# A change to a kernel

A Trainium2 kernel in Tile. Each change is traced through the code before it is run; then its result is given, and at the end why.

## The inputs

From the reference program:

~~~python
D_MODEL = 1024
BATCH = 1
SEQ = 256
DEPTH = 2
DEC_BATCH = 8
DEC_SEQ = 8
PAST_LEN = 256
PAGE_SIZE = 128
D_MIX = D_MODEL
HEAD_DIM = 64
D_ATT = (3 * D_MIX) // 8
D_REC = (3 * D_MIX) // 8
D_CONV = D_MIX - D_ATT - D_REC
N_HEADS_ATT = D_ATT // HEAD_DIM
N_HEADS_REC = D_REC // HEAD_DIM
DILATED_BRANCHES = ((128, 1), (512, 4), (2048, 16))
WIN_MAX = max(w for w, _ in DILATED_BRANCHES)
ROPE_THETA = 10000.0
CONV_WIDTH = 3
D_FF = -(-8 * D_MODEL // (3 * 256)) * 256
D_IN_PROJ = 3 * D_ATT + 4 * D_REC + 3 * D_CONV
Q_BLOCK = 128
REC_CHUNK = 64
NORM_EPS = 1e-6
kernel_name = 'hymba_dilated_hgrn2_shortconv_step'
_drawn_inputs = setup_inputs
def setup_inputs(seed: int = 0) -> dict:
    key = jax.random.key(seed)
    ks = jax.random.split(key, 20)
    wbuf = min(WIN_MAX, PAST_LEN)
    f32 = jnp.float32
    nrm = lambda k, s: jax.random.normal(k, s, f32)
    return {
        'x_prompt': nrm(ks[0], (BATCH, SEQ, D_MODEL)),
        'x_sample': nrm(ks[1], (DEC_BATCH, DEC_SEQ, D_MODEL)),
        'cache_k': nrm(ks[2], (DEPTH, DEC_BATCH, wbuf, N_HEADS_ATT, HEAD_DIM)),
        'cache_v': nrm(ks[3], (DEPTH, DEC_BATCH, wbuf, N_HEADS_ATT, HEAD_DIM)),
        'state_hgrn': 0.5 * nrm(ks[4], (DEPTH, DEC_BATCH, N_HEADS_REC, HEAD_DIM, HEAD_DIM)),
        'state_conv': nrm(ks[5], (DEPTH, DEC_BATCH, CONV_WIDTH - 1, D_CONV)),
        'c_prompt': nrm(ks[6], (BATCH, D_MODEL)),
        'c_sample': nrm(ks[7], (DEC_BATCH, D_MODEL)),
        'w_ada': 0.5 * D_MODEL ** -0.5 * nrm(ks[8], (DEPTH, D_MODEL, 6 * D_MODEL)),
        'b_ada': 0.01 * nrm(ks[9], (DEPTH, 6 * D_MODEL)),
        'w_in': D_MODEL ** -0.5 * nrm(ks[10], (DEPTH, D_MODEL, D_IN_PROJ)),
        'conv_w': CONV_WIDTH ** -0.5 * nrm(ks[11], (DEPTH, CONV_WIDTH, D_CONV)),
        'conv_b': 0.01 * nrm(ks[12], (DEPTH, D_CONV)),
        'hgrn_lb_logits': 0.5 * nrm(ks[13], (DEPTH, D_REC)),
        'hgrn_norm_w': 1.0 + 0.01 * nrm(ks[14], (DEPTH, D_REC)),
        'w_out': D_MIX ** -0.5 * nrm(ks[15], (DEPTH, D_MIX, D_MODEL)),
        'w_ffn_in': D_MODEL ** -0.5 * nrm(ks[16], (DEPTH, D_MODEL, 2 * D_FF)),
        'w_ffn_out': D_FF ** -0.5 * nrm(ks[17], (DEPTH, D_FF, D_MODEL)),
        'final_norm_w': 1.0 + 0.01 * nrm(ks[18], (D_MODEL,)),
    }
def setup_inputs(seed=0):
    import zlib
    import numpy as np
    out = dict(_drawn_inputs(seed))
    spreads = {}
    factors = {}
    for name, (base, spread) in spreads.items():
        noise = np.random.default_rng([zlib.crc32(name.encode()), seed]).standard_normal(out[name].shape)
        drawn = base * np.exp(spread * noise) if base else spread * noise
        out[name] = jnp.asarray(drawn.astype(out[name].dtype))
    for name, factor in factors.items():
        out[name] = (out[name] * factor).astype(out[name].dtype)
    return out
~~~

## The kernel

This version passes the check below. Parts that the changes do not touch are left out, as marked.

~~~python
from contextlib import ExitStack
import numpy as np
import concourse.bass as bass
import concourse.tile as tile
from concourse import mybir
from concourse._compat import with_exitstack
FT = mybir.dt.float32
FR = mybir.dt.float32r
I32 = mybir.dt.int32
AF = mybir.ActivationFunctionType
OP = mybir.AluOpType
AX = mybir.AxisListType
DEPTH, DM, SEQ, NB, DS, PAST = 2, 1024, 256, 8, 8, 256
NS = NB * DS
T = SEQ + NS
KT = DM // 128
HD = 64
DA = 384
DC = 256
NP = 3
DFF = 2816
KF = DFF // 128
DIN = 3 * DA + 4 * DA + 3 * DC
EPS = 1e-6
LEVELS = 7
RING, WSP = 7, 4
SLOT = 1024
QA, KA, VA, QR, FRG, IR, GR, BC, CC, XC = 0, 3, 6, 9, 12, 15, 18, 21, 23, 25
WIN_TILES = [t + i for t, n in ((FRG, 3), (QR, 3), (IR, 3), (KA, 3), (QA, 3), (GR, 3), (VA, 3), (CC, 2), (XC, 2), (BC, 2))
             for i in range(n)]
WFO_PARTS = ((0, 6), (6, 5), (11, 6), (17, 5))
START = {0: 0, 1: 0, 2: 0, 3: 1, 4: 1, 5: 2}
FILL = (2, 6)
ADA_UNITS = [(0, 2), (0, 4), (0, 3), (0, 5), (1, 1), (1, 0), (1, 2), (1, 4), (1, 3), (1, 5)]
# ... lines 35 to 37 left out
    def ada(n):
        for _ in range(n):
            plan.append(next(units))
# ... lines 41 to 65 left out
def trunk(ctx, tc, A):
    nc = tc.nc
    PS = bass.MemoryType.PSUM
    pinned = set()
    class Engine:
        def __init__(self, name):
            self.name, self.engine = name, getattr(nc, name)
        def __getattr__(self, op):
            f = getattr(self.engine, op)
            def call(*args, **kw):
                r = f(*args, **kw)
                if self.name in pinned:
                    tc.keep_in_program_order(r)
                return r
            return call
    V, S, G, P, D = (Engine(n) for n in ("vector", "scalar", "gpsimd", "tensor", "sync"))
    consts = ctx.enter_context(tc.tile_pool(name="consts", bufs=1))
    ring = ctx.enter_context(tc.tile_pool(name="ring", bufs=RING))
    wsp = ctx.enter_context(tc.tile_pool(name="wsp", bufs=WSP))
    work = ctx.enter_context(tc.tile_pool(name="work", bufs=2))
    psum = ctx.enter_context(tc.tile_pool(name="psum", bufs=1, space=PS))
    def ps_mm():
        return psum.tile([128, 512], FT, name="mm", tag="mm", bufs=3)
    def ps_s(shape):
        return psum.tile(list(shape), FT, name="s", tag="s", bufs=2)
    def bank_s():
        return ps_s([128, 512])
    def ps_t(shape):
        return psum.tile(list(shape), FT, name="t", tag="t", bufs=2)
    def ps_a(shape):
        return psum.tile(list(shape), FT, name="a", tag="a", bufs=1)
    def tmp(n=T):
        t = work.tile([128, T], FT, name="tmp", tag="tmp", bufs=5)
        return t[:, :n]
    def slot(e):
        kind, l, i = e
        if kind == "wfo":
            k0, n = WFO_PARTS[i % 4]
            o = 128 * (i // 4 * KF + k0)
            return A["wfo"][l, 128 * o:128 * (o + 128 * n)].rearrange("(p n) -> p n", p=128), 128 * n
        return A[{"ada": "wada", "ada0": "wada0"}.get(kind, kind)][l, i], SLOT
# ... lines 107 to 109 left out
    mh = consts.tile([128, KT, T], FR, name="mh")
    ml = consts.tile([128, KT, T], FR, name="ml")
    spare = [("win", 0, 4), ("win", 0, 5)]
    def split():
# ... lines 114 to 121 left out
        else:
            hi = wsp.tile([128, SLOT], FR, name="whi")
            lo = wsp.tile([128, SLOT], FR, name="wlo")
# ... lines 125 to 128 left out
        def low():
            V.tensor_tensor(lo[:, :n], raw[:, :n], hi[:, :n], op=OP.subtract)
            state["freed"] += 1
        return low
    def pump():
        while True:
            did = False
            i = state["load"]
            if i < len(items) and (i - state["freed"] < RING or items[i] in early_raw):
# ... lines 138 to 141 left out
                else:
                    raws[i] = ring.tile([128, SLOT], FT, name="raw")
# ... lines 144 to 156 left out
    def next_kind():
        return items[state["take"]][0] if state["take"] < len(items) else None
    def take_raw():
        pump()
        i = state["take"]
        state["take"] += 1
        return items[i], raws.pop(i)
    def free_raw(e):
        if e != ("ada0", 1, 0):
            state["freed"] += 1
        pump()
    def take(kind):
        for end in run_ada():
            end()()
        pump()
        i = state["take"]
        assert items[i][0] == kind, (items[i], kind)
        state["take"] += 1
        return ready.pop(i)
    def free(n=1):
        state["out"] -= n
        pump()
    sides, rate = [], [3]
    def tick(n=1):
        for _ in range(n):
            while sides:
                try:
                    next(sides[0])
                    break
                except StopIteration:
                    sides.pop(0)
    def finish_sides():
        while sides:
            tick()
    cT = consts.tile([128, KT, 32], FT, name="cT")
    x = consts.tile([128, KT, T], FT, name="x")
    C = {}
    def split_cols(t, cols):
        c = 0
        for name, n in cols:
            C[name] = t[:, c:c + n]
            c += n
    early_cols = [("ident", 128), ("fold", 36), ("fold0", 18), ("bada", DEPTH * 48), ("logits", 2 * NP)]
    early = consts.tile([128, sum(n for _, n in early_cols)], FT, name="early")
# ... lines 201 to 204 left out
    sil = consts.tile([128, KT, 32], FT, name="sil")
    mod = [consts.tile([128, 48, 9], FT, name=f"mod{l}") for l in range(DEPTH)]
    ada_ps = {}
    def ada_step():
# ... lines 209 to 221 left out
        def copy():
            sb = tmp(256)
            S.activation(sb, ps, AF.Copy)
            return lambda: end(sb)
        def end(sb):
# ... lines 227 to 237 left out
            for l, t0, j0, j1, one in groups:
                n = 2 * (j1 - j0)
                bb = bada[:, l, t0:t0 + n, None].to_broadcast([128, n, 9])
                V.scalar_tensor_tensor(mod[l][:, t0:t0 + n, :], pt[:, 2 * j0:2 * j1], one, bb, op0=OP.add, op1=OP.add)
        return copy
    def run_ada(n=99):
        ends = []
        while n and next_kind() in ("ada", "ada0"):
            end = ada_step()
            if end:
                ends.append(end)
            n -= 1
        return ends
    ones = consts.tile([128, 128], FT, name="ones")
    V.memset(ones, 1.0)
    bones = consts.tile([128, 128], FT, name="bones")
# ... lines 254 to 256 left out
    eps = consts.tile([128, 1], FT, name="eps")
    V.memset(eps, EPS)
    junk = consts.tile([128, 1], FT, name="junk")
    def cut(hl, n):
        hi, lo = hl
        return [(hi[:, 128 * k:128 * k + 128], lo[:, 128 * k:128 * k + 128]) for k in range(n)]
    def mm3(out, w, xs, start, stop):
        (whi, wlo), (xhi, xlo) = w, xs
        P.matmul(out, whi, xhi, start=start, stop=False)
        P.matmul(out, whi, xlo, start=False, stop=False)
        P.matmul(out, wlo, xhi, start=False, stop=stop)
    def mtile(kind, xs, order=None, bank=None, last=False):
        pieces = cut(take(kind), KT)
        ps = (bank or ps_mm)()
        for i, k in enumerate(order or range(KT)):
            mm3(ps[:, :T], pieces[k], xs[k], i == 0, i == KT - 1)
            if i % rate[0] == rate[0] - 1:
                tick()
        if not last:
            free()
        return ps
    def take3(kind):
        return [cut(take(kind), KT) for _ in range(3)]
# ... lines 280 to 293 left out
    def start(rb):
        banks = [ps_mm, ps_mm, ps_mm, lambda: ps_s([128, 512]), lambda: ps_s([128, 512]), lambda: ps_t([128, 512])]
        group, new, fill = [], [], []
        for b in range(4):
# ... lines 298 to 345 left out
    def hilo(hi, lo, src):
        S.activation(hi, src, AF.Copy)
        V.tensor_tensor(lo, src, hi, op=OP.subtract)
    sums = {}
    def add_square(k):
        if k == 0:
            sums["acc"] = work.tile([128, T], FT, name="sqacc", bufs=1)
            S.activation(sums["acc"], x[:, 0], AF.Square)
        elif k < KT - 1:
            sq = tmp()
            S.activation(sq, x[:, k], AF.Square)
            G.tensor_tensor(sums["acc"], sums["acc"], sq, op=OP.add)
        else:
            table(AF.Abs_reciprocal_sqrt, x[:, KT - 2, 0:1])
            sums["last"] = tmp()
            S.activation(sums["last"], x[:, k], AF.Square)
    def inv_rms(y, ps, width):
        S.activation(y, ps, AF.Abs_reciprocal_sqrt, bias=eps, scale=1.0 / width)
        t = tmp()
        V.scalar_tensor_tensor(t, ps, EPS * width, y, op0=OP.add, op1=OP.mult)
        V.scalar_tensor_tensor(t, t, -0.5 / width, y, op0=OP.mult, op1=OP.mult)
        V.scalar_tensor_tensor(y, t, 1.5, y, op0=OP.add, op1=OP.mult)
    def table(func, dep):
        S.activation(junk, dep, func)
    def per_seq(l, t):
        return mod[l][:, t, 1:9, None].to_broadcast([128, NB, DS])
    def seqs(ap):
        return ap.rearrange("p (b t) -> p b t", b=NB)
    hh = consts.tile([128, KT, T], FR, name="hh")
    hl = consts.tile([128, KT, T], FR, name="hl")
    h = [(hh[:, k], hl[:, k]) for k in range(KT)]
    class Modulation:
        def __init__(self, l, rb, sh, sc):
            self.l, self.rb, self.sh, self.sc, self.ts = l, rb, sh, sc, {}
        def scaled(self, k):
            self.ts[k] = tmp(SEQ)
            V.scalar_tensor_tensor(self.ts[k], x[:, k, :SEQ], mod[self.l][:, self.sc + k, 0:1], self.rb[:, :SEQ],
                                   op0=OP.mult, op1=OP.mult)
        def high(self, k):
            S.activation(hh[:, k, :SEQ], self.ts[k], AF.Identity, bias=mod[self.l][:, self.sh + k, 0:1], scale=1.0)
        def low(self, k):
            V.scalar_tensor_tensor(hl[:, k, :SEQ], self.ts[k], mod[self.l][:, self.sh + k, 0:1], hh[:, k, :SEQ],
                                   op0=OP.add, op1=OP.subtract)
        def us_seq(self, E, src, part, k0, k1, op):
            E.tensor_tensor(us_all[:, k0:k1].rearrange("p k (b t) -> p k b t", b=NB),
                            src[:, k0:k1].rearrange("p k (b t) -> p k b t", b=NB),
                            mod[self.l][:, part + k0:part + k1, 1:9, None].to_broadcast([128, k1 - k0, NB, DS]), op=op)
        def us_scale(self, E, k0, k1, first=False):
            self.us_seq(E, x[:, :, SEQ:] if first else us_all, self.sc, k0, k1, OP.mult)
        def us_shift(self, E, k0, k1):
            self.us_seq(E, us_all, self.sh, k0, k1, OP.add)
        def us_norm(self, E, k0, k1, first=True):
            E.tensor_tensor(us_all[:, k0:k1], x[:, k0:k1, SEQ:] if first else us_all[:, k0:k1],
                            self.rb[:, None, SEQ:].to_broadcast([128, k1 - k0, NS]), op=OP.mult)
        def us_high(self, k0, k1):
            S.activation(hh[:, k0:k1, SEQ:], us_all[:, k0:k1], AF.Copy)
        def us_low(self, k0, k1):
            V.tensor_tensor(hl[:, k0:k1, SEQ:], us_all[:, k0:k1], hh[:, k0:k1, SEQ:], op=OP.subtract)
    us_all = consts.tile([128, KT, NS], FT, name="us_all")
    def norm(finish, l=None, sh=None, sc=None, kind=None):
# ... lines 406 to 415 left out
        m.rb = work.tile([128, T], FT, name="rstd", bufs=1)
        inv_rms(m.rb, ps, DM)
        if kind:
            ends += run_ada(FILL[1])
            pinned.remove("tensor")
            m.us_norm(V, 0, 2, first=False)
            m.scaled(0)
            m.high(0)
            m.us_shift(V, 0, 2)
            m.us_high(0, 2)
            m.scaled(1)
            m.low(0)
            m.us_low(0, 2)
            m.high(1)
            m.low(1)
            m.us_norm(G, 2, KT, first=False)
            m.us_shift(G, 2, KT)
            folds = [end() for end in ends]
        free()
        pinned.clear()
        if not kind:
            return m.rb
        def before(k):
            if k > 1:
                m.scaled(k)
                m.high(k)
                if k == 2:
                    m.us_high(2, KT)
                m.low(k)
                if k == 2:
                    m.us_low(2, KT)
            if k == 1:
                for done in folds:
                    done()
            if k == KT - 1:
                table(AF.Silu if kind == "wfi" else AF.Sigmoid, hl[:, k, 0:1].bitcast(FT))
        return group, before
    def residual(l, g, m, ps):
        t = work.tile([128, NS], FT, name="rt")
        V.tensor_tensor(seqs(t), seqs(ps[:, SEQ:T]), per_seq(l, g + m), op=OP.mult)
        V.scalar_tensor_tensor(x[:, m, :SEQ], ps[:, :SEQ], mod[l][:, g + m, 0:1], x[:, m, :SEQ],
                               op0=OP.mult, op1=OP.add)
        V.tensor_tensor(x[:, m, SEQ:], x[:, m, SEQ:], t, op=OP.add)
        add_square(m)
    def begin():
        D.dma_start(cT, A["cT"])
        for i in (0, 4):
            D.dma_start(x[:, i:i + 4], A["xT"][:, i:i + 4])
        D.dma_start(early, A["early"])
        pump()
        S.activation(sil, cT, AF.Silu)
        ps = ps_t([128, T])
        acc = work.tile([128, T], FT, name="sqacc", bufs=1)
        for k in range(KT):
            sq = tmp() if k else acc
            S.activation(sq, x[:, k], AF.Square)
            if 0 < k < KT - 1:
                V.tensor_tensor(acc, acc, sq, op=OP.add)
        P.matmul(ps, ones, acc, start=True, stop=False)
        P.matmul(ps, ones, sq, start=False, stop=True)
        rb = work.tile([128, T], FT, name="rstd", bufs=1)
        inv_rms(rb, ps, DM)
        return rb
    late_cols = [("cos", T), ("sin", T), ("Bp", 384), ("Bs", PAST + 32), ("bmask", NB), ("sel", 64),
                 ("convw", DEPTH * 8), ("normw", DEPTH * NP), ("fnw", KT)]
    late = consts.tile([128, sum(n for _, n in late_cols)], FT, name="late")
    masks = consts.tile([128, LEVELS, 64], I32, name="masks")
    split_cols(late, late_cols)
    cos, sin, Bp, Bs, bmask, fnw = (C[n] for n in ("cos", "sin", "Bp", "Bs", "bmask", "fnw"))
    sel = C["sel"].rearrange("p (h c) -> p h c", h=2)
    convw = C["convw"].rearrange("p (l j i) -> p l j i", l=DEPTH, j=2)
    normw = C["normw"].rearrange("p (l c) -> p l c", l=DEPTH)
    AT = consts.tile([128, 2, 2, NP, 128], FT, name="AT")
    G.memset(AT, 0.0)
    ATs = consts.tile([128, NP, 64], FT, name="ATs")
    G.memset(ATs, 0.0)
    Qbd = consts.tile([128, NP, NB, 32], FT, name="Qbd")
    G.memset(Qbd, 0.0)
    lb = consts.tile([128, DEPTH, NP], FT, name="lb")
    lbc = consts.tile([128, DEPTH, NP], FT, name="lbc")
    def lower_bounds():
        mx = consts.tile([128, NP], FT, name="lmx")
        sm = consts.tile([128, 2, NP], FT, name="lsm")
        V.tensor_tensor(mx, logits[:, 0], logits[:, 1], op=OP.max)
        V.tensor_tensor(sm, logits, mx[:, None, :].to_broadcast([128, 2, NP]), op=OP.subtract)
        S.activation(sm, sm, AF.Exp)
        V.tensor_tensor(mx, sm[:, 0], sm[:, 1], op=OP.add)
        V.reciprocal(mx, mx)
        V.tensor_tensor(sm, sm, mx[:, None, :].to_broadcast([128, 2, NP]), op=OP.mult)
        V.tensor_tensor(mx, sm[:, 0], sm[:, 1], op=OP.add)
        V.tensor_tensor(lb[:, 0], sm[:, 0], sm[:, 0], op=OP.subtract)
        V.tensor_tensor(lb[:, 1], mx, sm[:, 0], op=OP.subtract)
        V.tensor_scalar(lbc, lb, -1.0, 1.0, op0=OP.mult, op1=OP.add)
    def heads(hp):
        return slice(64 * hp, 64 * hp + 64)
    def block_diagonal(q):
        for p in range(NP):
            for hp in range(2):
                G.tensor_copy(Qbd[heads(hp), p, :, 8 * hp:8 * hp + 8], seqs(q[heads(hp), p, SEQ:]))
    def hgrn(l, mp, q, f, kk, iv, ivs, s0, o, active, done):
        def level(i, Qt, Kt, sample):
            E, O = ps_s([128, 2, NP, 64]), ps_s([128, 2, NP, 64])
            for cp in range(2):
                for p in range(NP):
                    for par in range(2):
                        c = 64 * (2 * cp + par)
                        for hp, d in enumerate((E, O)):
                            P.matmul(d[heads(par), cp, p, :], Kt[heads(hp), p, c:c + 64], Qt[heads(hp), p, c:c + 64],
                                     start=True, stop=True)
            d = None
            if sample:
                d = ps_t([128, NP, 64])
                for p in range(NP):
                    for hp in range(2):
                        P.matmul(d[heads(hp), p, :], Kt[heads(hp), p, SEQ:], Qt[heads(hp), p, SEQ:],
                                 start=True, stop=True)
            return E, O, d
        def keep(i, E, O, d):
            m = masks[:, i, None, None, :].to_broadcast([128, 2, NP, 64])
            V.copy_predicated(AT[:, :, 0, :, 0:64], m, E)
            V.copy_predicated(AT[:, :, 1, :, 0:64], m, O)
            if d is not None:
                V.copy_predicated(ATs, masks[:, i, None, :].to_broadcast([128, NP, 64]), d)
        Q = mp.tile([128, NP, T], FT, name="Q1", tag="Qr", bufs=2)
        V.tensor_tensor(Q, q, f, op=OP.mult)
# ... lines 541 to 543 left out
        K, F = kk, f
        L = 1
        for i in range(1, 9):
# ... lines 547 to 549 left out
            elif i == 7:
                E, O = ps_s([128, 2, NP, 64]), ps_s([128, 2, NP, 64])
                for cp in range(2):
                    for p in range(NP):
                        for hp, d in enumerate((E, O)):
                            c = 128 * cp
                            P.matmul(d[0:64, cp, p, :], K[heads(hp), p, c:c + 64], Q[heads(hp), p, c + 64:c + 128],
                                     start=True, stop=True)
            else:
                cross = mp.tile([128, 2, NP, 128], FT, name="cross", tag="f", bufs=1)
                E, O = ps_s([128, NP, 128]), ps_s([128, NP, 128])
                for p in range(NP):
                    for hp, d in enumerate((E, O)):
                        P.matmul(d[:, p, :], K[heads(hp), p, 0:128], Q[heads(hp), p, 128:256], start=True, stop=True)
            W = T if L <= 4 else SEQ
            n = W // (2 * L)
            def halves(t):
                return t[:, :, :W].rearrange("p c (n two l) -> p c n two l", two=2, l=L)
            Fh = F[:, :, :W // L].rearrange("p c (n two) -> p c n two", two=2)
            if i < 8:
                Qn = mp.tile([128, NP, W], FT, name=f"Q{2 * L}", tag="Qr", bufs=2)
                V.tensor_tensor(halves(Qn)[:, :, :, 1], halves(Q)[:, :, :, 1],
                                Fh[:, :, :, 0, None].to_broadcast([128, NP, n, L]), op=OP.mult)
                S.activation(halves(Qn)[:, :, :, 0], halves(Q)[:, :, :, 0], AF.Copy)
            Kn = mp.tile([128, NP, W], FT, name=f"K{2 * L}", tag="Kr", bufs=2)
            V.tensor_tensor(halves(Kn)[:, :, :, 0], halves(K)[:, :, :, 0],
                            Fh[:, :, :, 1, None].to_broadcast([128, NP, n, L]), op=OP.mult)
            S.activation(halves(Kn)[:, :, :, 1], halves(K)[:, :, :, 1], AF.Copy)
            if i < 8:
                Fn = mp.tile([128, NP, W // (2 * L)], FT, name=f"F{2 * L}", bufs=1)
                V.tensor_tensor(Fn, Fh[:, :, :, 0], Fh[:, :, :, 1], op=OP.mult)
                F = Fn
                Q = Qn
            K = Kn
# ... lines 584 to 595 left out
            if L == 8:
                K8, F8 = mp.tile([128, NP, NS], FT, name="K8", bufs=1), F
# ... lines 598 to 600 left out
        osq = mp.tile([128, NP, T], FT, name="osq", tag="Qr", bufs=2)
        def out(d, c, n):
            V.tensor_copy(o[:, :, c:c + n], d)
            S.activation(osq[:, :, c:c + n], d, AF.Square)
# ... lines 605 to 607 left out
        for u in range(2 * NP):
            for j in range(4):
                b = 4 * (u % 2) + j
                P.matmul(ps[32 * j:32 * j + 32, u, :], Qbd[:, u // 2, b, :], s0[:, u // 2, b, :], start=True, stop=True)
            if u % 2:
                yield
        so = mp.tile([128, 2 * NP, 64], FT, name="so", bufs=1)
        S.activation(so, ps, AF.Copy)
        yield
        d = ps_t([128, NP, NS])
        for p in range(NP):
            for hp in range(2):
                P.matmul(d[heads(hp), p, :], ivs[heads(hp), p, :], ATs[heads(hp), p, :], start=True, stop=False,
                         skip_group_check=True)
            for g in range(2):
                for hp in range(2):
                    P.matmul(d[heads(hp), p, 32 * g:32 * g + 32], so[:, 2 * p + g, :], sel[:, hp, :], start=False, stop=True,
                             skip_group_check=True)
        out(d, SEQ, NS)
        yield
        d = ps_t([128, NP, 128])
        for p in range(NP):
            for hp in range(2):
                c = 128 * p + 64 * hp
                P.matmul(d[heads(hp), p, :], iv[:, 0, c:c + 64], AT[:, 0, hp, p, :], start=True, stop=True)
        out(d, 0, 128)
        d = ps_t([128, NP, 128])
        for p in range(NP):
            for hp in range(2):
                c = 128 * p + 64 * hp
                P.matmul(d[heads(hp), p, :], iv[:, 1, c:c + 64], AT[:, 1, hp, p, :], start=True, stop=False)
            for hp in range(2):
                c = 128 * p + 64 * hp
                P.matmul(d[heads(hp), p, :], iv[:, 0, c:c + 64], cross[:, hp, p, :], start=False, stop=True)
        out(d, 128, 128)
        yield
        KTp = mp.tile([128, 2, NP, 128], FT, name="KTp", tag="Kr", bufs=2)
        for j in range(2):
            pt = ps_t([128, NP, 128])
            for p in range(NP):
                P.transpose(pt[:, p, :], K[:, p, 128 * j:128 * j + 128], ident)
            S.activation(KTp[:, j], pt, AF.Copy)
        pt = ps_t([64, NP, 128])
        for p in range(NP):
            P.transpose(pt[:, p, :], K8[:, p, :], ident)
        KTs = mp.tile([128, NP, 64], FT, name="KTs", bufs=1)
        for hp in range(2):
            S.activation(KTs[heads(hp)], pt[:, :, 64 * hp:64 * hp + 64], AF.Copy)
        yield
        pS = ps_s([128, NP, 128])
        for p in range(NP):
            for j in range(2):
                P.matmul(pS[:, p, :], KTp[:, j, p, :], iv[:, j, 128 * p:128 * p + 128], start=j == 0, stop=j == 1)
        hs = mp.tile([128, NP, 64], FT, name="hs", bufs=1)
        for hp in range(2):
            S.activation(hs[heads(hp)], pS[heads(hp), :, 64 * hp:64 * hp + 64], AF.Copy)
        D.dma_start(A["o_hp"][l], hs)
        yield
        for p in range(NP):
            ps = ps_t([128, T])
            P.matmul(ps, bones, osq[:, p], start=True, stop=True)
            inv_rms(osq[:, p], ps, HD)
            G.tensor_tensor(o[:, p], o[:, p], osq[:, p], op=OP.mult)
            yield
        for p in range(NP):
            Vx = mp.tile([128, NB, 64], FT, name="Vx", tag="F2", bufs=1)
            G.tensor_tensor(Vx, ivs[:, p, None, :].to_broadcast([128, NB, 64]),
                            bmask[:, :, None].to_broadcast([128, NB, 64]), op=OP.mult)
            G.tensor_tensor(s0[:, p], s0[:, p], F8[:, p, SEQ // 8:, None].to_broadcast([128, NB, 64]), op=OP.mult)
            yield
            pS = ps_s([128, NB, 64])
            for hp in range(2):
                P.matmul(pS[heads(hp)].rearrange("p b d -> p (b d)"), KTs[heads(hp), p, :],
                         Vx[heads(hp)].rearrange("p b d -> p (b d)"), start=True, stop=True)
            V.tensor_tensor(s0[:, p], s0[:, p], pS, op=OP.add)
            D.dma_start(A["o_hs"][l, :, p], s0[:, p])
        done()
    def rope(dst, ps):
        rot = tmp()
        for a, b, s in ((0, 32, -1.0), (32, 0, 1.0), (64, 96, -1.0), (96, 64, 1.0)):
            S.activation(rot[a:a + 32, :], ps[b:b + 32, :T], AF.Copy, scale=s)
        V.tensor_tensor(dst, ps[:, :T], cos, op=OP.mult)
        G.tensor_tensor(rot, rot, sin, op=OP.mult)
        V.tensor_tensor(dst, dst, rot, op=OP.add)
    def softmax(mp, sc, ps, bias, parts):
        n = parts[-1][1]
        V.scalar_tensor_tensor(sc[:, :n], ps[:, :n], HD ** -0.5, bias, op0=OP.mult, op1=OP.add)
        st = mp.tile([128, 3, 2], FT, name="smst", bufs=2)
        for i, (a, b) in enumerate(parts):
            V.tensor_reduce(st[:, 0, i:i + 1], sc[:, a:b], axis=AX.X, op=OP.max, negate=True)
        for i, (a, b) in enumerate(parts):
            S.activation(sc[:, a:b], sc[:, a:b], AF.Exp, bias=st[:, 0, i:i + 1], scale=1.0,
                         accum_out=st[:, 1, i:i + 1])
        m = len(parts)
        V.reciprocal(st[:, 2, :m], st[:, 1, :m])
        for i, (a, b) in enumerate(parts):
            G.tensor_scalar(sc[:, a:b], sc[:, a:b], st[:, 2, i:i + 1], None, op0=OP.mult)
    def attention(l, q, k, v, vs, mix, active):
        with tc.tile_pool(name=f"att{l}", bufs=2) as mp:
            units = [("p", 0, p) for p in range(NP)] + [("s", g, p) for g in range(2) for p in range(NP)]
            sc, PT, po, Kc, Vc = {}, {}, {}, {}, {}
            def caches(g):
                for c in (2 * g, 2 * g + 1):
                    Kc[c] = mp.tile([128, 2, NP, PAST], FT, name="Kc", bufs=2)
                    D.dma_start(Kc[c], A["ck"][l, c])
                    Vc[c] = mp.tile([128, 2, 2, DA], FT, name="Vc", bufs=2)
                    D.dma_start(Vc[c], A["cv"][l, c])
            def scores(i):
                kind, g, p = units[i]
                sc[i] = mp.tile([128, 2, 384], FT, name="sc")
                if kind == "p":
                    pss = []
                    for hp in range(2):
                        r = heads(hp)
                        ps = ps_s([128, 384])
                        P.matmul(ps[:, 0:128], q[r, p, 0:128], k[r, p, 0:128], start=True, stop=True)
                        P.matmul(ps[:, 128:384], q[r, p, 128:256], k[r, p, 0:256], start=True, stop=True)
                        pss.append(ps)
                    for hp in range(2):
                        softmax(mp, sc[i][:, hp], pss[hp], Bp, ((0, 128), (128, 384)))
                else:
                    ps = ps_s([128, PAST + 32])
                    for j in range(4):
                        P.matmul(ps[32 * j:32 * j + 32, 0:PAST], Qbd[:, p, 4 * g + j, :],
                                 Kc[2 * g + j // 2][:, j % 2, p, :], start=True, stop=True)
                    for j in range(4):
                        P.matmul(ps[32 * j:32 * j + 32, PAST:], Qbd[:, p, 4 * g + j, :],
                                 k[:, p, SEQ + 32 * g:SEQ + 32 * g + 32], start=True, stop=True)
                    softmax(mp, sc[i][:, 0], ps, Bs, ((0, PAST + 32),))
            def flip(i):
                kind, g, p = units[i]
                PT[i] = mp.tile([128, 2, 384], FT, name="PT")
                if kind == "p":
                    for hp in range(2):
                        pt = ps_t([128, 384])
                        for j in range(3):
                            P.transpose(pt[:, 128 * j:128 * j + 128], sc[i][:, hp, 128 * j:128 * j + 128], ident)
                        S.activation(PT[i][:, hp], pt, AF.Copy)
                else:
                    pt = ps_t([128, 384])
                    for j in range(2):
                        P.transpose(pt[:, 128 * j:128 * j + 128], sc[i][:, 0, 128 * j:128 * j + 128], ident)
                    P.transpose(pt[0:32, 256:384], sc[i][:, 0, PAST:PAST + 32], ident)
                    S.activation(PT[i][:, 0, 0:256], pt[:, 0:256], AF.Copy)
                    S.activation(PT[i][32 * g:32 * g + 32, 0, 256:384], pt[0:32, 256:384], AF.Copy)
            def values(i):
                kind, g, p = units[i]
                if kind == "p":
                    oa = ps_t([128, SEQ])
                    for hp in range(2):
                        c = 128 * p + 64 * hp
                        P.matmul(oa[heads(hp), 0:128], v[:, 0, c:c + 64], PT[i][:, hp, 0:128], start=True, stop=True)
                    for hp in range(2):
                        c = 128 * p + 64 * hp
                        P.matmul(oa[heads(hp), 128:256], v[:, 0, c:c + 64], PT[i][:, hp, 128:256], start=True, stop=False)
                    for hp in range(2):
                        c = 128 * p + 64 * hp
                        P.matmul(oa[heads(hp), 128:256], v[:, 1, c:c + 64], PT[i][:, hp, 256:384], start=False, stop=True)
                    hi, lo = mix[p]
                    hilo(hi[:, :SEQ], lo[:, :SEQ], oa)
                else:
                    pv = ps_t([128, 128])
                    r = slice(32 * g, 32 * g + 32)
                    P.matmul(pv, PT[i][r, 0, 256:384], vs[r, 128 * p:128 * p + 128], start=True, stop=False,
                             skip_group_check=True)
# ... lines 773 to 778 left out
                    po[i] = mp.tile([128, 128], FT, name="po")
                    S.activation(po[i], pv, AF.Copy)
            def place(i):
# ... lines 782 to 788 left out
                for hp in range(2):
                    r = heads(hp)
                    hilo(hi[r, c:c + 32].rearrange("p (j t) -> p j t", j=4),
                         lo[r, c:c + 32].rearrange("p (j t) -> p j t", j=4),
# ... lines 793 to 812 left out
    for l in range(DEPTH):
        with tc.tile_pool(name=f"mix{l}", bufs=1) as mp:
            up = mp.tile([128, 2, SEQ + 2], FT, name="up")
            us = mp.tile([128, 2, NB, DS + 2], FT, name="us")
            c0 = mp.tile([128, 2, NB, 2], FT, name="c0")
            mix = [(mh[:, k], ml[:, k]) for k in range(KT)]
            qR = mp.tile([128, NP, T], FT, name="qR")
            kR = mp.tile([128, NP, T], FT, name="kR")
            gs = mp.tile([128, NP, T], FT, name="gs")
            cc = mp.tile([128, 2, T], FT, name="cc")
            v = mp.tile([128, 2, DA], FT, name="v")
            vs = mp.tile([64, DA], FT, name="vs")
            o = mp.tile([128, NP, T], FT, name="o")
            hstack = ExitStack()
            hpool = hstack.enter_context(tc.tile_pool(name=f"hgrn{l}", bufs=1))
            s0 = hpool.tile([128, NP, NB, 64], FT, name="s0")
            q = hpool.tile([128, NP, T], FT, name="q", tag="Qr", bufs=2)
            f = hpool.tile([128, NP, T], FT, name="f", tag="f", bufs=1)
            kk = hpool.tile([128, NP, T], FT, name="kk", tag="Kr", bufs=2)
            iv = hpool.tile([128, 2, DA], FT, name="iv")
            ivs = hpool.tile([128, NP, 64], FT, name="ivs")
            def later(t, src, dst=None):
                first = t
                while len(first.shape) > 2:
                    first = first[:, 0]
                G.tensor_copy(first[:, 0:1], hl[:, KT - 1, 0:1].bitcast(FT))
                D.dma_start(t if dst is None else dst, src)
            def conv(j):
                w = convw[:, l, j]
                for dst, tap in ((cc[:, j, :SEQ], lambda i: up[:, j, i:i + SEQ]),
                                 (seqs(cc[:, j, SEQ:]), lambda i: us[:, j, :, i:i + DS])):
                    V.tensor_scalar(dst, tap(0), w[:, 0:1], w[:, 3:4], op0=OP.mult, op1=OP.add)
                    for i in (1, 2):
                        V.scalar_tensor_tensor(dst, tap(i), w[:, i:i + 1], dst, op0=OP.mult, op1=OP.add)
            def feature_out(t, ps):
                if FRG <= t < FRG + 3:
                    p = t - FRG
                    S.activation(f[:, p], ps[:, :T], AF.Sigmoid)
                    S.activation(kk[:, p], ps[:, :T], AF.Sigmoid, scale=-1.0)
                    V.tensor_scalar(f[:, p], f[:, p], lbc[:, l, p:p + 1], lb[:, l, p:p + 1], op0=OP.mult, op1=OP.add)
                    V.tensor_scalar(kk[:, p], kk[:, p], lbc[:, l, p:p + 1], None, op0=OP.mult)
                elif QR <= t < QR + 3:
# ... lines 855 to 879 left out
            def gate_rec():
                for p in range(NP):
                    V.scalar_tensor_tensor(o[:, p], o[:, p], normw[:, l, p:p + 1], gs[:, p], op0=OP.mult, op1=OP.mult)
                    hilo(*mix[3 + p], o[:, p])
            def token_major(p, ps, dst, samples):
                a = tmp()
                S.activation(a, ps[:, :T], AF.Copy)
                pt = ps_t([128, 3, 128])
                for j in range(2):
                    P.transpose(pt[:, j, :], a[:, 128 * j:128 * j + 128], ident)
                P.transpose(pt[0:NS, 2, :], a[:, SEQ:], ident)
                S.activation(dst[:, :, 128 * p:128 * p + 128], pt[:, 0:2], AF.Copy)
                samples(p, pt[0:NS, 2, :])
            def iv_samples(p, a):
                for hp in range(2):
                    S.activation(ivs[heads(hp), p, :], a[:, 64 * hp:64 * hp + 64], AF.Copy)
            def v_samples(p, a):
                S.activation(vs[:, 128 * p:128 * p + 128], a, AF.Copy)
            if l == 0:
                early_raw["ada0", 1, 0] = s0.rearrange("p a b c -> p (a b c)")[:, :SLOT]
                pinned.update(("vector", "scalar", "tensor", "sync"))
                first = start(begin())
                pinned.clear()
                later(late, A["late"])
                later(masks.bitcast(FT), A["masks"], masks)
                later(s0, A["s0"][0])
            else:
                first = mtiles(group, h, before=before)
                later(s0, A["s0"][l])
            later(c0, A["c0"][l])
            G.memset(up[:, :, 0:2], 0.0)
# ... lines 911 to 914 left out
            def hgrn_done():
                hstack.close()
                active.remove("hgrn")
                rate[0] = 2
            def add_hgrn():
                rate[0] = 3
                active.add("hgrn")
                sides.append(hgrn(l, hpool, q, f, kk, iv, ivs, s0, o, active, hgrn_done))
            if l == 0:
                add_hgrn()
            for t in WIN_TILES[len(first):]:
# ... lines 926 to 929 left out
                if t in (IR + 2, VA + 2):
                    active.add(t)
                if t == VA + 2:
                    D.dma_start(A["o_vp"][l], v)
# ... lines 934 to 936 left out
            D.dma_start(A["o_cp"][l], up[:, :, SEQ:])
            D.dma_start(A["o_cs"][l], us[:, :, :, DS:])
            order = [6, 7, 3, 4, 5, 0, 1, 2]
            for m, ps in enumerate(mtiles(take3("wout"), mix, order, before=lambda k: finish_sides() if k == 0 else None)):
# ... lines 941 to 945 left out
        with tc.tile_pool(name=f"ffn{l}", bufs=1) as fp:
            ah = fp.tile([128, KF, T], FR, name="ah")
            al = fp.tile([128, KF, T], FR, name="al")
            act = [(ah[:, k], al[:, k]) for k in range(KF)]
            ys = fp.tile([128, 3, T], FT, name="ys")
            def gated(k, pg, pu):
                a = tmp()
                S.activation(a, pg[:, :T], AF.Silu)
                V.tensor_tensor(a, a, pu[:, :T], op=OP.mult)
                hilo(*act[k], a)
            pend = mtiles(group, h, before=before)
            for k in range(KF):
                while len(pend) < 2:
                    pend.append(mtile("wfi", h, bank=bank_s if k == 1 else None))
                gated(k, pend.pop(0), pend.pop(0))
            for m in range(KT):
                ps = ps_mm()
                for part in range(4):
                    k0, n = WFO_PARTS[part]
                    pieces = cut(take("wfo"), n)
                    for k in range(n):
                        mm3(ps[:, :T], pieces[k], act[k0 + k], k0 + k == 0, k0 + k == KF - 1)
                    if m < KT - 1 or part < 3:
                        free()
                if m < KT - 1:
                    residual(l, 40, m, ps)
                    if l == DEPTH - 1 and m >= 4:
                        S.activation(ys[:, m - 4], x[:, m], AF.Copy, scale=fnw[:, m:m + 1])
                elif l < DEPTH - 1:
                    group, before = norm(lambda: residual(l, 40, m, ps), l + 1, 0, 8, "win")
                else:
                    rb = norm(lambda: residual(l, 40, m, ps))
                    for k in (0, 1, 2, 3, 7):
                        y = tmp()
                        V.scalar_tensor_tensor(y, x[:, k], fnw[:, k:k + 1], rb, op0=OP.mult, op1=OP.mult)
                        if k == 0:
                            G.tensor_tensor(ys, ys, rb[:, None, :].to_broadcast([128, 3, T]), op=OP.mult)
                        D.dma_start(A["o_y"][:, k], y)
                    D.dma_start(A["o_y"][:, 4:7], ys)
def _constants():
    half = HD // 2
    freqs = (10000.0 ** (-np.arange(half, dtype=np.float64) / half))
    pos = np.concatenate([np.arange(SEQ), PAST + np.tile(np.arange(DS), NB)]).astype(np.float64)
    ang = np.tile(freqs, 4)[:, None] * pos[None, :]
    c = {"cos": np.cos(ang).astype(np.float32), "sin": np.sin(ang).astype(np.float32)}
    c["ident"] = np.eye(128, dtype=np.float32)
    r, n = np.arange(128)[:, None], np.arange(36)[None, :]
    c["fold"] = ((r // 32 == n // 9) & (r % 32 == n % 9)).astype(np.float32)
    n = n[:, :18]
    c["fold0"] = ((r // 64 == n // 9) & (r % 32 == n % 9)).astype(np.float32)
    def bias(d):
        n = np.zeros(d.shape)
        for win, dil in ((128, 1), (512, 4), (2048, 16)):
            n += (d >= 0) & (d <= win) & (d % dil == 0)
        return np.where(n > 0, np.log(np.maximum(n, 1)), -1e30).astype(np.float32)
    i = np.arange(128)[:, None]
    c["Bp"] = np.concatenate([bias(i - np.arange(128)[None, :]), bias(128 + i - np.arange(256)[None, :])], axis=1)
    r, n = np.arange(128), np.arange(32)
    t, j = r % DS, r // 32
    d = np.where(n[None, :] // DS == j[:, None], t[:, None] - n[None, :] % DS, -1)
    bs = np.concatenate([bias(PAST + t[:, None] - np.arange(PAST)[None, :]), bias(d)], axis=1)
    c["Bs"] = bs
    masks = np.zeros((128, LEVELS, 64), np.int32)
    s, t = (np.arange(128) % 64)[:, None], np.arange(64)[None, :]
    masks[:, 0] = s == t
    for lv in range(1, LEVELS):
        L = 2 ** (lv - 1)
        masks[:, lv] = (s // (2 * L) == t // (2 * L)) & (s % (2 * L) < L) & (t % (2 * L) >= L)
    c["masks"] = masks
    c["bmask"] = (np.arange(128)[:, None] % 64 // DS == np.arange(NB)[None, :]).astype(np.float32)
    r, c2 = np.arange(128)[:, None, None], np.arange(32)[None, None, :]
    c["sel"] = ((r // 32 == c2 // DS) & (r % 32 == DS * np.arange(2)[None, :, None] + c2 % DS)).astype(np.float32)
    return c
def _feat(a, n):
    a = a.reshape(a.shape[:-1] + (n, 128))
    return np.moveaxis(a, -1, 0)
def _layout(i):
    f = {k: np.asarray(v) for k, v in i.items()}
    d = _constants()
    xt = np.concatenate([f["x_prompt"].reshape(SEQ, DM), f["x_sample"].reshape(NS, DM)], axis=0)
    d["xT"] = xt.T.reshape(KT, 128, T).transpose(1, 0, 2)
    c = np.concatenate([f["c_prompt"], f["c_sample"], np.zeros((23, DM), np.float32)], axis=0)
    d["cT"] = c.T.reshape(KT, 128, 32).transpose(1, 0, 2)
    wa = f["w_ada"].reshape(DEPTH, KT, 128, 6, 1024)
    d["wada"] = np.stack([wa[l, :, :, p] for l, p in ADA_UNITS])
    a = wa[0, :, :, :2].reshape(4, 2, 128, 2, 4, 256)
    d["wada0"] = a.transpose(4, 0, 2, 3, 1, 5).reshape(4, 4, 128, SLOT)
    d["bada"] = _feat(f["b_ada"], 48)
    d["logits"] = _feat(f["hgrn_lb_logits"], NP)
    names = ("ident", "fold", "fold0", "bada", "logits")
    d["early"] = np.concatenate([d.pop(n).reshape(128, -1) for n in names], axis=1)
    w = f["w_in"].reshape(DEPTH, KT, 128, DIN // 128, 128)
    d["win"] = w[:, :, :, WIN_TILES].transpose(0, 3, 2, 1, 4).reshape(DEPTH, len(WIN_TILES), 128, SLOT)
    d["wout"] = f["w_out"].reshape(DEPTH, KT, 128, KT, 128).transpose(0, 3, 2, 1, 4).reshape(DEPTH, KT, 128, SLOT)
    d["wfi"] = (f["w_ffn_in"].reshape(DEPTH, KT, 128, 2, KF, 128).transpose(0, 4, 3, 2, 1, 5)
                .reshape(DEPTH, 2 * KF, 128, SLOT))
    w = f["w_ffn_out"].reshape(DEPTH, KF, 128, KT, 128)
    d["wfo"] = np.concatenate([w[:, k0:k0 + n, :, m].transpose(0, 2, 1, 3).reshape(DEPTH, -1)
                               for m in range(KT) for k0, n in WFO_PARTS], axis=1)
    ck = f["cache_k"].reshape(DEPTH, 4, 2, PAST, NP, 128)
    d["ck"] = ck.transpose(0, 1, 5, 2, 4, 3)
    cv = f["cache_v"].reshape(DEPTH, 4, 2, 2, 128, DA)
    d["cv"] = cv.transpose(0, 1, 4, 2, 3, 5)
    a = f["state_hgrn"].reshape(DEPTH, NB, NP, 2, HD, HD).transpose(0, 3, 4, 2, 1, 5)
    d["s0"] = a.reshape(DEPTH, 128, NP, NB, HD)
    d["c0"] = f["state_conv"].reshape(DEPTH, NB, 2, 2, 128).transpose(0, 4, 3, 1, 2)
    cw = np.concatenate([f["conv_w"], f["conv_b"][:, None]], axis=1)
    d["convw"] = cw.reshape(DEPTH, 4, 2, 128).transpose(3, 0, 2, 1)
    d["normw"] = _feat(f["hgrn_norm_w"], NP)
    d["fnw"] = _feat(f["final_norm_w"], KT)
    names = ("cos", "sin", "Bp", "Bs", "bmask", "sel", "convw", "normw", "fnw")
    d["late"] = np.concatenate([d.pop(n).reshape(128, -1) for n in names], axis=1)
    return {k: np.ascontiguousarray(v) for k, v in d.items()}
_OUTS = {"o_y": (128, KT, T), "o_kT": (DEPTH, 128, NP, T), "o_vp": (DEPTH, 128, 2, DA), "o_vs": (DEPTH, 64, DA),
         "o_hp": (DEPTH, 128, NP, HD), "o_hs": (DEPTH, 128, NP, NB, HD), "o_cp": (DEPTH, 128, 2, 2),
         "o_cs": (DEPTH, 128, 2, NB, 2)}
def kernel(**inputs):
    import concourse.bacc as bacc
    from concourse.bass_utils import run_bass_kernel_spmd
    arrays = _layout(inputs)
    nc = bacc.Bacc("TRN2", target_bir_lowering=False, num_devices=1)
    A = {n: nc.dram_tensor(n, a.shape, mybir.dt.from_np(a.dtype), kind="ExternalInput").ap() for n, a in arrays.items()}
    for n, s in _OUTS.items():
        A[n] = nc.dram_tensor(n, s, FT, kind="ExternalOutput").ap()
    with tile.TileContext(nc, schedule_with_timeline_sim=True) as tc:
        trunk(tc, A)
    r = run_bass_kernel_spmd(nc, [arrays], core_ids=[0]).results[0]
    y = r["o_y"].transpose(1, 0, 2).reshape(DM, T).T
    k = r["o_kT"].transpose(0, 3, 2, 1).reshape(DEPTH, T, 6, HD)
    vp = r["o_vp"].transpose(0, 2, 1, 3).reshape(DEPTH, 1, SEQ, 6, HD)
    vs = r["o_vs"].reshape(DEPTH, NB, DS, 6, HD)
    hp = r["o_hp"].transpose(0, 2, 1, 3).reshape(DEPTH, 1, 6, HD, HD)
    hs = r["o_hs"].transpose(0, 3, 2, 1, 4).reshape(DEPTH, NB, 6, HD, HD)
    cp = r["o_cp"].transpose(0, 3, 2, 1).reshape(DEPTH, 1, 2, DC)
    cs = r["o_cs"].transpose(0, 3, 4, 2, 1).reshape(DEPTH, NB, 2, DC)
    c = np.ascontiguousarray
    return (c(y[:SEQ].reshape(1, SEQ, DM)), c(y[SEQ:].reshape(NB, DS, DM)),
            c(k[:, :SEQ].reshape(DEPTH, 1, SEQ, 6, HD)), c(vp), c(hp), c(cp),
            c(k[:, SEQ:].reshape(DEPTH, NB, DS, 6, HD)), c(vs), c(hs), c(cs))
~~~

## The check

Each version is built for the chip and then run in the instruction-level simulator with its race detector on. The run must end, and the outputs must be finite and agree with the reference within bounds. A version can fail by a data race, a semaphore race, a deadlock, NaN or inf, wrong values, a read of memory that it has not written, or a refusal by the build. The simulator fills memory that was never written with NaN and refuses most reads of bytes that still belong to an earlier tile. Tile gives a tile its slot at its first write; tiles of one tag take their slots in the order in which the code first writes them, while other ready work may be reordered; a deadlock over slots is found when the kernel is built.

## Change 1, to the kernel above

~~~diff
--- before.py
+++ after.py
@@ -476,7 +476,7 @@
         rb = work.tile([128, T], FT, name="rstd", bufs=1)
         inv_rms(rb, ps, DM)
         return rb
-    late_cols = [("cos", T), ("sin", T), ("Bp", 384), ("Bs", PAST + 32), ("bmask", NB), ("sel", 64),
+    late_cols = [("cos", T), ("sin", T), ("Bp", 384), ("Bs", PAST + 32), ("bmask", 4), ("sel", 64),
                  ("convw", DEPTH * 8), ("normw", DEPTH * NP), ("fnw", KT)]
     late = consts.tile([128, sum(n for _, n in late_cols)], FT, name="late")
     masks = consts.tile([128, LEVELS, 64], I32, name="masks")
@@ -670,16 +670,18 @@
             G.tensor_tensor(o[:, p], o[:, p], osq[:, p], op=OP.mult)
             yield
         for p in range(NP):
-            Vx = mp.tile([128, NB, 64], FT, name="Vx", tag="F2", bufs=1)
-            G.tensor_tensor(Vx, ivs[:, p, None, :].to_broadcast([128, NB, 64]),
-                            bmask[:, :, None].to_broadcast([128, NB, 64]), op=OP.mult)
+            Vx = mp.tile([128, 4, 64], FT, name="Vx", tag="F2", bufs=1)
+            G.tensor_tensor(Vx, ivs[:, p, None, :].to_broadcast([128, 4, 64]),
+                            bmask[:, :, None].to_broadcast([128, 4, 64]), op=OP.mult)
             G.tensor_tensor(s0[:, p], s0[:, p], F8[:, p, SEQ // 8:, None].to_broadcast([128, NB, 64]), op=OP.mult)
             yield
-            pS = ps_s([128, NB, 64])
-            for hp in range(2):
-                P.matmul(pS[heads(hp)].rearrange("p b d -> p (b d)"), KTs[heads(hp), p, :],
-                         Vx[heads(hp)].rearrange("p b d -> p (b d)"), start=True, stop=True)
-            V.tensor_tensor(s0[:, p], s0[:, p], pS, op=OP.add)
+            for g in range(2):
+                pS = ps_s([128, 4, 64])
+                for hp in range(2):
+                    r = slice(64 * hp + 32 * g, 64 * hp + 32 * g + 32)
+                    P.matmul(pS[heads(hp)].rearrange("p b d -> p (b d)"), KTs[r, p, :],
+                             Vx[r].rearrange("p b d -> p (b d)"), start=True, stop=True)
+                V.tensor_tensor(s0[:, p, 4 * g:4 * g + 4], s0[:, p, 4 * g:4 * g + 4], pS, op=OP.add)
             D.dma_start(A["o_hs"][l, :, p], s0[:, p])
         done()
     def rope(dst, ps):
@@ -1012,7 +1014,7 @@
         L = 2 ** (lv - 1)
         masks[:, lv] = (s // (2 * L) == t // (2 * L)) & (s % (2 * L) < L) & (t % (2 * L) >= L)
     c["masks"] = masks
-    c["bmask"] = (np.arange(128)[:, None] % 64 // DS == np.arange(NB)[None, :]).astype(np.float32)
+    c["bmask"] = (np.arange(128)[:, None] % 32 // DS == np.arange(4)[None, :]).astype(np.float32)
     r, c2 = np.arange(128)[:, None, None], np.arange(32)[None, None, :]
     c["sel"] = ((r // 32 == c2 // DS) & (r % 32 == DS * np.arange(2)[None, :, None] + c2 % DS)).astype(np.float32)
     return c
~~~

### Trace

1. The diff, hunk by hunk.
- Hunk 1: `("bmask", NB)` becomes `("bmask", 4)` in `late_cols`. The tile `late` shrinks by 4 columns, and the offsets of `sel`, `convw`, `normw` and `fnw` move.
- Hunk 2a: `Vx` (pool `hgrn{l}`, tag `F2`, bufs 1) goes from [128, 8, 64] to [128, 4, 64]. Its GpSimd multiply broadcasts over 4.
- Hunk 2b: one `pS` of [128, 8, 64] becomes two of [128, 4, 64] (PSUM tag `s`, bufs 2). Each takes two matmuls whose operands are the 32 partitions `r`. Each has a VectorE add into `s0[:, p, 4g:4g+4]`.
- Hunk 3: the host `bmask` becomes [128, 4], equal to 1 where `(r % 32) // 8 == j`.

2. Layout of `late`. Do device and host columns still agree?
- Device: 320 + 320 + 384 + 288 + 4 + 64 + 16 + 6 + 8 = 1410.
- Host: `d["late"]` concatenates the same names in the same order, and `bmask` reshapes to [128, 4]. The total is also 1410.
- `split_cols` derives each offset from the list, so `sel` starts at column 1316 on both sides. In the printed lines `bmask` is read only by the `Vx` multiply.

3. `Vx` and tag `F2`. The other tile under this tag is `Fn` with name `F2` at L = 1, of shape [128, 3, 160] fp32, which is 1920 bytes per partition. The old `Vx` was 2048 bytes and the new one is 1024, so the slot is now 1920 bytes and space shrinks. `G.tensor_tensor(Vx, ...)` writes all of `Vx` before the matmuls read it. Both operands are in SBUF, which GpSimd may access. With bufs 1, `Vx` of p + 1 waits for the four matmuls of p. Those matmuls need only `KTs`, `Vx` and an `s` slot.

4. Values. What do the rows hold? `iv_samples` writes `ivs[heads(hp), p, :]` from `pt[0:NS, 2, :]`, so partition 64·hp + s holds sample token s = 8b + t of head hp. `KTs[heads(hp)]` is written from `pt[:, :, 64*hp:64*hp+64]`, with the same token rows.
- hp = 0, g = 0: r = 0:32, tokens 0..31, batches 0..3. The mask at partition 13 has (13 % 32) // 8 = 1, so column j = 1, and the result goes to `s0[:, p, 1]`. Token 13 belongs to batch 1.
- hp = 0, g = 1: r = 32:64. Partition 45 gives (13) // 8 = 1, so batch 4 + 1 = 5. Token 45 // 8 = 5.
- hp = 1, g = 1: r = 96:128. Partition 127 gives 31 // 8 = 3, so batch 7. It holds token 63 of head 1, which is batch 7.
- Each output `pS[64hp + k, j, d]` is the sum over the 8 tokens of batch 4g + j of K[k]·V[d]. The old sum had the same terms plus masked zeros, so the arithmetic is unchanged.

5. Matmul operands. Shapes: lhsT [32, 64], rhs [32, 256], out [64, 256] fp32, which is 1 KiB and fits one bank.
- Operand start partitions over (g, hp): (0,0) 0, (0,1) 64, (1,0) 32, (1,1) 96. Output starts are 0 and 64.
- Both operands use the same `r`, so their start partitions agree.
- Is a start of 96 legal? The Trainium skill, TensorE: Matmul & The Clock Gate, states that the tile position follows the operands' start partitions at 0, 32, 64 or 96, and it reports a measured four-row packing with K = 32.
- The same page carries a remark that quadrant 3 is unsupported. That remark stands in the description of the XBUS-to-column-group table, not the row start.
- The column tiles here start at 0 and 64 and are 64 wide, exactly as before the change.
- An operand starting at partition 96 appears in no printed line of the old kernel. The largest row start there is 64, plus 32 in `PT[i][r, 0, 256:384]`. The stated rule admits 96, and this stays the new item.

6. PSUM collisions between row tiles. The Trainium skill, PSUM — Partial Sum Buffer, warns that two TensorE writes from different row tiles of one tiling mode into one bank and quadrant collide, while different quadrants of one bank ran clean.
- Within one `pS`: hp = 0 (row tile 0 or 32) writes partitions 0:64, quadrants 0 and 1. hp = 1 (row tile 64 or 96) writes partitions 64:128, quadrants 2 and 3. The bank is shared and the quadrants are disjoint.
- Across g: row tiles 0 and 32 both write partitions 0:64. `pS = ps_s([128, 4, 64])` sits inside the `for g` loop, so each g has its own tile, padded to a whole bank.
- If g = 1 reuses the slot of g = 0, it can do so only after that tile is released, which follows the VectorE add that read it. That add follows both matmuls of g = 0.
- The same holds for p + 1, g = 0 against p, g = 0 or g = 1. No two row tiles meet unordered in one bank and quadrant.

7. Written bits and coverage. All four matmuls have `start=True, stop=True` and overwrite. A start clears bits only on the quadrants it writes, and nothing accumulates afterwards. The two matmuls together cover all 128 partitions × 256 columns, which is everything the add reads from `pS`.

8. Slots of tag `s`. Each p now takes two tiles instead of one. There is no `yield` between the allocation and the add, so both tiles are written and consumed within one tick.
- Could the main stream hold both slots at that moment? A `bank_s` tile or a `pss` pair would have to wait on something that follows the new tiles. Each new `pS` is released by an add that depends only on its own matmuls and on the GpSimd scale of `s0[:, p]`, which is traced before the `yield`.
- With one slot held elsewhere, g = 1 waits for the add of g = 0 and then proceeds. At most one slot is needed for progress, the same need as the single old tile.
- In `scores`, the readers of `pss` are traced inside the same call. The interleaving in `attention` and `mtiles` is partly left out and is not guessed at.

9. The adds and the store. Each add has one SBUF input (`s0` slice, contiguous 256 elements, partition 0) and one PSUM input, which is legal for VectorE. The two adds are neighbours on VectorE and touch disjoint columns, b 0:4 and b 4:8. Both follow `G.tensor_tensor(s0[:, p], s0[:, p], F8...)` by a tracked read-after-write. `D.dma_start(A["o_hs"][l, :, p], s0[:, p])` is traced after both and reads their union. No manual semaphore is added or removed, and the old add's wait for its matmuls is replaced by one per half.

10. Weighing. Layout, mask, sums, coverage and slot progress all close. The riskiest new access is the matmul with g = 1, hp = 1, whose operands `KTs[96:128]` and `Vx[96:128]` start at partition 96. The listed tile positions admit it, and `r` is shared by both operands. The row-tile hazard is closed by `pS = ps_s([128, 4, 64])` inside the `g` loop. A build refusal of the start at 96 is the main remaining possibility. The forecast is a pass.

Verdict before the run: it passes the check (chance of passing: 66 in 100).

### Result

The version passed the check.

## Why change 1 passed

A near version failed with a data race:

~~~text
PsumBankConflict: PSUM bank conflict (core 0): PE WRITE(s_1514) and the earlier PE WRITE(s_1514) both use PSUM bank 7, partitions 0-31, and nothing orders them: the earlier instruction is PE instruction #816 and engine PE is only synchronized with PE instructions through #757. PSUM collision: two Tensor Engine matmuls from different row tiles (stationary operands at SBUF partitions 0 and 32, tiling mode 32x64) write the same PSUM bank quadrant (partitions 0-63 and 0-63) without ordering. The PE array runs different row tiles of one tiling mode concurrently; on trn2 this is NRT error 1004 (PSUM_COLLISION) at 4 or more fp32 columns per matmul and silently wrong sums at 1-2 columns.
[cut]
~~~

From that version to this one:

~~~diff
--- before.py
+++ after.py
@@ -676,11 +676,11 @@
             G.tensor_tensor(s0[:, p], s0[:, p], F8[:, p, SEQ // 8:, None].to_broadcast([128, NB, 64]), op=OP.mult)
             yield
-            pS = ps_s([128, NB, 64])
             for g in range(2):
+                pS = ps_s([128, 4, 64])
                 for hp in range(2):
                     r = slice(64 * hp + 32 * g, 64 * hp + 32 * g + 32)
-                    P.matmul(pS[heads(hp), 4 * g:4 * g + 4].rearrange("p b d -> p (b d)"), KTs[r, p, :],
+                    P.matmul(pS[heads(hp)].rearrange("p b d -> p (b d)"), KTs[r, p, :],
                              Vx[r].rearrange("p b d -> p (b d)"), start=True, stop=True)
-            V.tensor_tensor(s0[:, p], s0[:, p], pS, op=OP.add)
+                V.tensor_tensor(s0[:, p, 4 * g:4 * g + 4], s0[:, p, 4 * g:4 * g + 4], pS, op=OP.add)
             D.dma_start(A["o_hs"][l, :, p], s0[:, p])
         done()
~~~

The change splits one 64-row contraction into two 32-row ones. For hp = 0 the operands `KTs[r, p, :]` and `Vx[r]` start at partition 0 (g = 0) or 32 (g = 1), and both matmuls write PSUM partitions 0:64. The rule comes from the Trainium skill, PSUM — Partial Sum Buffer: two unordered TensorE writes from different row tiles of one tiling mode into one bank and quadrant collide, disjoint columns or not. The message reports such a pair.

The near version kept `pS = ps_s([128, NB, 64])` above the `g` loop: one 2 KiB tile, one bank, written at `pS[heads(hp), 4 * g:4 * g + 4]`. The message names one tile twice (`s_1514`), stationary partitions 0 and 32, mode 32x64 and outputs 0-63, which matches the hp = 0 matmuls of g = 0 and g = 1. Only queue order lay between them.

The passing version has `pS = ps_s([128, 4, 64])` inside the loop. Each g gets its own bank-padded tile, and a reused slot waits for the VectorE add that read it. Within a tile the two `hp` matmuls write quadrants 0-1 and 2-3. The original kernel was safe through `heads(hp)`: one row tile per quadrant pair. A chip run of this version: not run.

The trace in hindsight. The forecast was right. Step 6 decided it, naming row tiles 0 and 32 on partitions 0:64 and the allocation inside the `g` loop. The build accepted the operand start at partition 96 (steps 5 and 10), and no slot deadlock arose on tag `s`; the chip's behaviour at 96 is not run. Step 8 rested on left-out lines of `attention` and `mtiles` and said so. Step 3's slot size of 1920 bytes rested on L = 1 at the first `Fn`, with part of that loop left out, and step 5's remark on earlier row starts covered printed lines only. That remark holds for the row starts of matmul operands alone: `rope` reads `ps[b:b + 32, :T]` at b = 96, and matmul outputs such as `ps[32 * j:32 * j + 32, u, :]` start at 96 for j = 3. The clean runs on different quadrants that step 6 cites are, on that page, of pairs of different engines, not of two row tiles.

To carry over. When a matmul's contraction is split into 32-partition row slices that write the same output partitions, check that each slice's output lies in its own PSUM tile; disjoint columns of one bank do not separate row tiles.
